# A change to a kernel

A Trainium2 kernel in raw Bass. Each change is traced through the code before it is run; then its result is given, and at the end why.

## The inputs

From the reference program:

~~~python
D_MODEL = 1024
BATCH = 1
SEQ = 1024
DEPTH = 2
DEC_BATCH = 1
DEC_SEQ = 64
PAST_LEN = 512
CHUNK = 64
QBLK = 128
N_A = DEPTH // 2
N_B = DEPTH - N_A
H_A = 8
DK_A = 64
DV_A = 2 * DK_A
QA = H_A * 2 * DK_A
H_B = 16
KV_B = 4
G_B = H_B // KV_B
DH_B = 64
D_FF = 2816
CONV_W = 3
PLE_DIM = 256
N_BUCKETS = 32
MAX_DIST = 128
EPS = 1e-6
NEG = -1e30
kernel_name = "yoco_diffattn_fox_stream_step"
_drawn_inputs = setup_inputs
def setup_inputs(seed: int = 0) -> dict:
    key = jax.random.key(seed)
    ks = jax.random.split(key, 32)
    def nrm(k, shape, scale):
        return jax.random.normal(k, shape, jnp.float32) * scale
    D = D_MODEL
    return {
        'x_prompt': nrm(ks[0], (BATCH, SEQ, D), 1.0),
        'x_sample': nrm(ks[1], (DEC_BATCH, DEC_SEQ, D), 1.0),
        'p_prompt': nrm(ks[2], (DEPTH, BATCH, SEQ, PLE_DIM), 1.0),
        'p_sample': nrm(ks[3], (DEPTH, DEC_BATCH, DEC_SEQ, PLE_DIM), 1.0),
        'cache_a_k': nrm(ks[4], (N_A, DEC_BATCH, H_A, PAST_LEN, 2 * DK_A), 1.0),
        'cache_a_v': nrm(ks[5], (N_A, DEC_BATCH, H_A, PAST_LEN, DV_A), 1.0),
        'cache_b_k': nrm(ks[6], (DEC_BATCH, KV_B, PAST_LEN, DH_B), 1.0),
        'cache_b_v': nrm(ks[7], (DEC_BATCH, KV_B, PAST_LEN, DH_B), 1.0),
        'cache_b_logf': jax.nn.log_sigmoid(nrm(ks[8], (DEC_BATCH, H_B, PAST_LEN), 1.0) + 2.0),
        'state_ffn_conv': nrm(ks[9], (DEPTH, DEC_BATCH, CONV_W - 1, 2 * D_FF), 1.0),
        'attn_norm': 1.0 + nrm(ks[10], (DEPTH, D), 0.01),
        'w_qkv_a': nrm(ks[11], (N_A, D, 3 * QA), D ** -0.5),
        'lambda_qk': nrm(ks[12], (N_A, 4, DK_A), 0.1),
        'subln_a': 1.0 + nrm(ks[13], (N_A, DV_A), 0.01),
        'w_o_a': nrm(ks[14], (N_A, H_A * DV_A, D), (H_A * DV_A) ** -0.5),
        'rel_bias': nrm(ks[15], (N_BUCKETS, H_A), 0.5),
        'kv_norm': 1.0 + nrm(ks[16], (D,), 0.01),
        'w_kvf_b': nrm(ks[17], (D, 2 * KV_B * DH_B + H_B), D ** -0.5),
        'b_f': 2.0 + nrm(ks[18], (H_B,), 0.1),
        'w_q_b': nrm(ks[19], (N_B, D, H_B * DH_B), D ** -0.5),
        'w_o_b': nrm(ks[20], (N_B, H_B * DH_B, D), (H_B * DH_B) ** -0.5),
        'ffn_norm': 1.0 + nrm(ks[21], (DEPTH, D), 0.01),
        'w_ffn_in': nrm(ks[22], (DEPTH, D, 2 * D_FF), D ** -0.5),
        'ffn_conv_w': nrm(ks[23], (DEPTH, CONV_W, 2 * D_FF), CONV_W ** -0.5),
        'ffn_conv_b': nrm(ks[24], (DEPTH, 2 * D_FF), 0.01),
        'w_ffn_out': nrm(ks[25], (DEPTH, D_FF, D), D_FF ** -0.5),
        'ple_norm': 1.0 + nrm(ks[26], (DEPTH, D), 0.01),
        'w_ple_gate': nrm(ks[27], (DEPTH, D, D), D ** -0.5),
        'w_ple_proj': nrm(ks[28], (DEPTH, PLE_DIM, D), PLE_DIM ** -0.5),
        'final_norm': 1.0 + nrm(ks[29], (D,), 0.01),
    }
def setup_inputs(seed=0):
    import zlib
    import numpy as np
    out = dict(_drawn_inputs(seed))
    spreads = {}
    factors = {'cache_b_logf': 28.199,
     'attn_norm': 4.536,
     'subln_a': 7.956,
     'kv_norm': 23.065,
     'ffn_norm': 5.054,
     'ffn_conv_b': 7.19,
     'ple_norm': 64.0,
     'final_norm': 34.438,
     'cache_a_k': 8.0,
     'cache_a_v': 8.0,
     'cache_b_k': 3.498,
     'cache_b_v': 5.118,
     'b_f': 3.295}
    for name, (base, spread) in spreads.items():
        noise = np.random.default_rng([zlib.crc32(name.encode()), seed]).standard_normal(out[name].shape)
        drawn = base * np.exp(spread * noise) if base else spread * noise
        out[name] = __import__('jax').numpy.asarray(drawn.astype(out[name].dtype))
    for name, factor in factors.items():
        out[name] = (out[name] * factor).astype(out[name].dtype)
    return out
~~~

## The kernel

This version passes the check below. Parts that the changes do not touch are left out, as marked.

~~~python
from contextlib import ExitStack
import numpy as np
import concourse.bass as bass
from concourse import mybir
F32 = mybir.dt.float32
F32R = mybir.dt.float32r
ALU = mybir.AluOpType
ACT = mybir.ActivationFunctionType
AX = mybir.AxisListType
P = 128
D = 1024
KT = D // P
TP, TS = 1024, 64
T = TP + TS
PAST = 512
DFF = 2816
NFF = DFF // P
NU = 2 * NFF
# ... lines 19 to 26 left out
NK = TP + PAST + TS
RELW = 384
CHUNK = 1024
A_CHUNKS, A_JOBS = 8, 6 * 2 + 2 * 11
F_GROUPS = NFF // 2
F_CHUNKS, F_JOBS = 4 + 2, 8 + 22
# ... lines 33 to 35 left out
def plan():
    at, c, g = {}, 0, 0
    for name, dc, dg in (
        ("A", 4 * A_CHUNKS, 4 * A_JOBS),
        ("F0", F_GROUPS * F_CHUNKS, F_GROUPS * F_JOBS),
# ... lines 41 to 43 left out
        ("F1", F_GROUPS * F_CHUNKS, F_GROUPS * F_JOBS),
        ("P1", P_CHUNKS, P_JOBS),
    ):
        at[name] = (c, g)
        c, g = c + dc, g + dg
    at["end"] = (c, g)
    return at
# ... lines 51 to 62 left out
ADDS = {"A": 0, "F0": 96, "B": 96 + 24 * F_GROUPS, "F1": 192 + 24 * F_GROUPS}
GS = {"A": group_starts("A"), "B": group_starts("B")}
# ... lines 65 to 72 left out
def program(nc, x_prompt, x_sample, p_prompt, p_sample, cache_a_k, cache_a_v, cache_b_k, cache_b_v,
# ... lines 74 to 77 left out
    at = plan()
    ctx = ExitStack()
    with ctx:
# ... lines 81 to 89 left out
        w_raw = [place(W0 + CHUNK * s, [P, CHUNK]) for s in range(2)]
        w_hi = [place(W0 + CHUNK * (2 + s), [P, CHUNK], F32R) for s in range(2)]
        w_lo = [place(W0 + CHUNK * (4 + s), [P, CHUNK], F32R) for s in range(2)]
        C0 = W0 + 6 * CHUNK
# ... lines 94 to 111 left out
        zero = small[:, 26:27]
# ... lines 113 to 155 left out
        bias_hi = place(PA + 7552 + T, [P, 256], F32R)
        bias_lo = place(PA + 7808 + T, [P, 256], F32R)
        osq = place(PA + 8064 + T, [P, P])
        END = PA + 8192 + T
        q_both = place(S0, [P, 2, T], F32R)
        q_pick = place(S0 + 2 * T, [P, 2, T], F32R)
        k_twice = place(S0 + 4 * T, [P, NK], F32R)
        k_gates = place(S0 + 6784, [P, NK], F32R)
        v_both = place(S0 + 6784 + NK, [P, 13, P], F32R)
        PB = S0 + 6784 + NK + 13 * P
        bT_hi = place(PB, [P, 2, 512], F32R)
        bT_lo = place(PB + 1024, [P, 2, 512], F32R)
        p_b = [[place(PB + 2048 + 2048 * s + 1024 * m, [P, 1024]) for m in range(2)] for s in range(2)]
        p_b.append([place(S0 + 4 * T + NK, [P, 768]), place(PB + 6144 + 2 * T, [P, 768])])
        vb_raw = place(PB + 4096, [P, 13, DHB])
        kdup = place(PB + 2048, [P, 13, P])
        o_rawb = place(PB + 6144, [P, 2, T])
        ff_hi = [place(S0 + 4 * T * b, [P, 2, T], F32R) for b in range(2)]
        ff_lo = [place(S0 + 4 * T * b + 2 * T, [P, 2, T], F32R) for b in range(2)]
        ubuf = [place(S0 + 8 * T + 1096 * s, [P, T + 4]) for s in range(2)]
        cg = place(S0 + 8 * T + 2192, [P, T + 2])
        cv = place(S0 + 8 * T + 2192 + 1096, [P, T + 2])
        sig = place(S0 + 8 * T + 2192 + 2192, [P, T + 2])
        ffr = place(S0 + 8 * T + 2192 + 2192, [P, T + 2])
        tail_rows = place(S0 + 8 * T, [88, 2, P])
        ptok = place(S0 + 4 * T, [P, 9, PLE])
        pj = place(S0 + 4 * T, [P, KT, T])
        gate = place(S0 + 12 * T, [P, 3, 384])
        kvtok = place(S0, [P, 4, 9, P])
        kvraw = [place(S0 + 4608 + T * s, [P, T]) for s in range(2)]
        F0 = S0 + 6784 + NK
        fb = [place(F0 + T * s, [16, T]) for s in range(6)]
        c_first = place(F0 + T, [16, NK], F32R)
        lcat = place(N0 + 2 * T, [16, PAST + TS])
        yb = place(H0, [P, KT, T])
        ytok = [place(S0 + 1024 * s, [P, D]) for s in range(4)]
        assert 4 * max(END, N0 + 4 * T, PB + 6144 + 2 * T + 768) + base <= nc.sbuf_usable_end, (
            4 * max(END, N0 + 4 * T) + base, nc.sbuf_usable_end)
        ps = ctx.enter_context(nc.psum_tensor("ps", [P, 8, 512], F32))
        psf = ps[:, :, :].rearrange("p a b -> p (a b)")
        rel_dram = nc.dram_tensor("rel_rows_dram", [P, 8, RELW], F32, kind="Internal")
        def sem(name):
            return ctx.enter_context(nc.semaphore(name))
        rows_loaded, consts_loaded = sem("rows_loaded"), sem("consts_loaded")
        rows_turned, rows_kept = sem("rows_turned"), sem("rows_kept")
        rel_widened, rel_made, rel_copied, rel_stored = sem("rel_widened"), sem("rel_made"), sem("rel_copied"), sem("rel_stored")
        setup_v, setup_a, setup_g = sem("setup_v"), sem("setup_a"), sem("setup_g")
        ident_loaded, tok_loaded = sem("ident_loaded"), [sem(f"tok_loaded{s}") for s in range(4)]
        x_turned, x_kept = sem("x_turned"), sem("x_kept")
        w_loaded = [sem("w_loaded0"), sem("w_loaded1")]
        w_high, w_split = sem("w_high"), sem("w_split")
        gemm_done, chunk_done = sem("gemm_done"), sem("chunk_done")
        sq_done, acc_done, mean_done, rstd_done = sem("sq_done"), sem("acc_done"), sem("mean_done"), sem("rstd_done")
        hn_done, hh_done, hl_done = sem("hn_done"), sem("hh_done"), sem("hl_done")
        q_high, qkv_kept = sem("q_high"), sem("qkv_kept")
        k_high, k_low, v_high, v_low = sem("k_high"), sem("k_low"), sem("v_high"), sem("v_low")
        side_loaded, side_high, side_low = sem("side_loaded"), sem("side_high"), sem("side_low")
        bias_masked = sem("bias_masked")
        k_stored, v_stored = sem("k_stored"), sem("v_stored")
        t_done, t_high, t_free = sem("t_done"), sem("t_high"), sem("t_free")
        s_done, max_done, exp_done = sem("s_done"), sem("max_done"), sem("exp_done")
        rz_done, ratio_done, diff_done = sem("rz_done"), sem("ratio_done"), sem("diff_done")
        pv_done, o_done, osq_done, orstd_done, on_done = sem("pv_done"), sem("o_done"), sem("osq_done"), sem("orstd_done"), sem("on_done")
        ot_done, ot_kept = sem("ot_done"), sem("ot_kept")
        act_high, act_low = sem("act_high"), sem("act_low")
        add_done = sem("add_done")
        u_kept, pad_set, conv_step, sig_done = sem("u_kept"), sem("pad_set"), sem("conv_step"), sem("sig_done")
        gated, ff_made, ff_high, ff_low = sem("gated"), sem("ff_made"), sem("ff_high"), sem("ff_low")
        tail_turned, tail_kept, conv_stored = sem("tail_turned"), sem("tail_kept"), sem("conv_stored")
        p_loaded, p_turned, p_high, p_low = sem("p_loaded"), sem("p_turned"), sem("p_high"), sem("p_low")
        pj_kept, gate_done, gated_pj = sem("pj_kept"), sem("gate_done"), sem("gated_pj")
        kvf_kept, kv_stored, lf_step_v, lf_step_a, lf_loaded, lf_stored = (
            sem("kvf_kept"), sem("kv_stored"), sem("lf_step_v"), sem("lf_step_a"), sem("lf_loaded"), sem("lf_stored"))
        tail_set, pad_done, ple_added = sem("tail_set"), sem("pad_done"), sem("ple_added")
        pick_made, gates_cleared, q_paired, picked = sem("pick_made"), sem("gates_cleared"), sem("q_paired"), sem("picked")
        scaled0, scaled1 = sem("scaled0"), sem("scaled1")
        o_half, o_first = sem("o_half"), sem("o_first")
        ln_done, oln_done = sem("ln_done"), sem("oln_done")
        c_high, c_low = sem("c_high"), sem("c_low")
        y_turned, y_kept_v, y_kept_a = sem("y_turned"), sem("y_kept_v"), sem("y_kept_a")
        y_stored = [sem(f"y_stored{s}") for s in range(4)]
        G_ATTN, G_FFN, G_PLE, G_KV, G_FIN = 0, 16, 32, 48, 56
        NORMS = [(G_ATTN, 1), (G_FFN, 1), (G_PLE, 1), (G_KV, 1), (G_ATTN + 8, 0), (G_FFN + 8, 1), (G_PLE + 8, 1),
                 (G_FIN, 1)]
        STATS = [sum(s for _, s in NORMS[:n]) for n in range(8)]
        def reg(i, per, const):
            return i * per + const
        def unit_counts(kind, i, u):
            if kind == "A":
                return dict(
                    first=isinstance(i, int) and u == 0, s=lambda k: reg(i, 36, 18 * u + k), n=lambda k: reg(i, 18, 9 * u + k),
                    T=lambda k: reg(i, 2 * T_A, T_A * u + 8 + k), H=lambda k: reg(i, 2 * H_A_, H_A_ * u + 2 + k),
                    V=lambda k: reg(i, 2 * NG["A"], NG["A"] * u + k))
            t0, h0, v0, nb = 8 * T_A + T_KVF, 8 * H_A_, 8 * NG["A"], NG["B"]
            return dict(
                first=False, b=lambda k: reg(i, 18, 9 * u + k), s=lambda k: reg(i, 36, 144 + 18 * u + k), n=lambda k: reg(i, 18, 72 + 9 * u + k),
                T=lambda k: reg(i, T_B, t0 + 4 + nb * u + k), H=lambda k: reg(i, T_B, h0 + 4 + nb * u + k),
                V=lambda k: reg(i, 2 * nb, v0 + nb * u + k))
        block = ctx.enter_context(nc.Block())
        @block.sync
        def _(sp):
            for src, r in ((attn_norm, G_ATTN), (ffn_norm, G_FFN), (ple_norm, G_PLE)):
# ... lines 258 to 267 left out
            def load_chunk(c, i, per, dst, src):
                if not (isinstance(i, int) and i == 0 and c < 2):
                    sp.wait_ge(w_split, reg(i, per, c - 1))
                sp.dma_start(dst, src).then_inc(w_loaded[c % 2], 16)
            def columns_chunk(c, i, per, w, n0, n=P):
                dst = w_raw[c % 2][:, :].rearrange("p (k n) -> p k n", n=P)[:, :, 0:n]
                load_chunk(c, i, per, dst, w.rearrange("(k p) n -> p k n", p=P)[:, :, bass.ds(n0, n)])
            def rows_chunk(c, i, per, w, r0, half):
                dst = w_raw[c % 2][:, :].rearrange("p (k n) -> p k n", n=512)
                src = w.rearrange("(k p) n -> p k n", p=P)[:, bass.ds(r0, 2), 512 * half:512 * half + 512]
                load_chunk(c, i, per, dst, src)
# ... lines 279 to 283 left out
                    rows_chunk(6 + half, i, A_CHUNKS, w_o_a[0], reg(i, 2, 0), half)
            mixer_a(0)
            with sp.Fori(1, 4) as i:
                mixer_a(i)
            def ffn(l):
                c0 = at[f"F{l}"][0]
                def up(c, i, j):
                    for kt in range(2):
                        for half in range(2):
                            columns_chunk(c + 2 * kt + half, i, 12, w_ffn_in[l],
                                          reg(i, 256 * j[0], 256 * j[1] + 128 * kt + DFF * half))
                def down(c, i, j):
                    for half in range(2):
                        rows_chunk(c + half, i, 12, w_ffn_out[l], reg(i, 2 * j[0], 2 * j[1]), half)
                up(c0, 0, (0, 0))
                with sp.Fori(0, 5) as i:
                    up(c0 + 4, i, (2, 1))
                    down(c0 + 8, i, (2, 0))
                    up(c0 + 10, i, (2, 2))
                    down(c0 + 14, i, (2, 1))
                down(c0 + 64, 0, (0, 10))
            def ple(l):
                c0 = at[f"P{l}"][0]
                for half in range(2):
                    rows_chunk(c0 + half, 0, 0, w_ple_proj[l], 0, half)
                with sp.Fori(0, 4) as i:
                    for u in range(2):
                        columns_chunk(c0 + 2 + u, i, 2, w_ple_gate[l], reg(i, 256, 128 * u))
            ffn(0)
            ple(0)
            c0 = at["K"][0]
            columns_chunk(c0, 0, 0, w_kvf_b, 512, 16)
            for n in range(4):
                columns_chunk(c0 + 1 + n, 0, 0, w_kvf_b, 128 * n)
            c0 = at["B"][0]
            with sp.Fori(0, 4) as i:
                for u in range(2):
                    columns_chunk(c0 + u, i, B_CHUNKS, w_q_b[0], reg(i, 256, 128 * u))
                for half in range(2):
                    rows_chunk(c0 + 2 + half, i, B_CHUNKS, w_o_b[0], reg(i, 2, 0), half)
            ffn(1)
            ple(1)
        @block.gpsimd
        def _(pool):
            pool.memset(mean_w, 1.0 / D).then_inc(setup_g, 1)
            pool.memset(zero, 0.0).then_inc(setup_g, 1)
            pool.memset(eps_col, EPS * DVA).then_inc(setup_g, 1)
# ... lines 331 to 352 stand in the diff
                pe.matmul(out, a_hi, b_hi, start=start, stop=False, skip_group_check=True)
                pe.matmul(out, a_hi, b_lo, start=False, stop=False, skip_group_check=True)
                return pe.matmul(out, a_lo, b_hi, start=False, stop=stop, skip_group_check=True)
            def column_jobs(c, i, per, before=None, first_h=None, segments=(0, 1, 2)):
                slot = c % 2
                if 0 in segments:
                    pe.wait_ge(w_split, reg(i, per, c + 1))
                for s in segments:
                    a, n = SEGS[s]
                    if before is not None:
                        before(s)
                    for k in range(KT):
                        if first_h is not None:
                            pe.wait_ge(hl_done, first_h + KT * s + k + 1)
                        m = three(ps[:, s, 0:n], w_hi[slot][:, 128 * k:128 * k + 128],
                                  w_lo[slot][:, 128 * k:128 * k + 128], h_hi[:, k, a:a + n], h_lo[:, k, a:a + n],
                                  k == 0, k == KT - 1)
                    m.then_inc(gemm_done if s < 2 else chunk_done, 1)
            def row_jobs(c, i, per, hi, lo, freed, jobs_before, always=False, ready=None):
                for half in range(2):
                    slot = (c + half) % 2
                    pe.wait_ge(w_split, reg(i, per, c + half + 1))
                    for n in range(4):
                        for s, (a, w) in enumerate(SEGS):
                            j = 12 * half + 3 * n + s
                            if j >= 4 or always:
                                pe.wait_ge(freed, jobs_before(j - 3))
                            if ready is not None and j < 3:
                                ready(s)
                            out = ps[:, 4 + j % 4, 0:w]
                            for k in range(2):
                                cc = 512 * k + 128 * n
                                m = three(out, w_hi[slot][:, cc:cc + 128], w_lo[slot][:, cc:cc + 128],
                                          hi[:, k, a:a + w], lo[:, k, a:a + w], k == 0, k == 1)
                            m.then_inc(gemm_done if j % 12 < 11 else chunk_done, 1)
            def norm(n):
                if not NORMS[n][1]:
                    return
                pe.wait_ge(acc_done, 7 * (STATS[n] + 1))
                for s, (a, w) in enumerate(SEGS):
                    pe.matmul(ps[:, s, 0:w], mean_w[:, :], acc[:, a:a + w], start=True, stop=True).then_inc(mean_done, 1)
            pe.wait_ge(ident_loaded, 16)
            for b in range(9):
                rows = P if b < 8 else TS
                pe.wait_ge(tok_loaded[b % 4], 16 * (b // 4 + 1))
                for half in range(2):
                    g = 2 * b + half
# ... lines 400 to 428 left out
            def scores_a(t, m, uc):
# ... lines 430 to 439 left out
                for c0, c1, kh, kl, kc in pieces:
# ... lines 441 to 444 left out
                    first = max(0, width - (256 if t < 8 else 192))
                    b0, b1 = max(c0, first), c1
                    if b0 < b1:
                        o = 256 - width
                        for part in (bias_hi, bias_lo):
                            last = pe.matmul(psf[:, s0 + b0:s0 + b1], ident_r[:, :], part[:, b0 + o:b1 + o],
                                             start=False, stop=part is bias_lo, skip_group_check=True)
                last.then_inc(s_done, 1)
            def next_queries(uc, following, t):
                if following is not None and 9 <= t <= 11:
                    c, i, per = following
                    column_jobs(c, i, per, lambda s: pe.wait_ge(exp_done, uc["s"](17 if s < 2 else 18)),
                                segments=(t - 9,))
            def attention_a(uc, following):
                def values(t, g):
                    k = GS["A"][t] + g
                    if g == 0 and (t or not uc["first"]):
# ... lines 462 to 464 left out
                    for b, (_, vi, r) in enumerate(groups[g]):
                        v = vc[r:P, vi - 9] if vi >= 9 else v_a[r:P, vi]
                        for part in (aT_hi, aT_lo):
                            mm = pe.matmul(ps[:, 6, 0:256], part[r:P, k % 2, 128 * b:128 * b + 128],
                                           v.rearrange("p a d -> p (a d)"), start=g == 0 and b == 0 and part is aT_hi,
                                           stop=g == len(groups) - 1 and b == len(groups[g]) - 1 and part is aT_lo,
# ... lines 471 to 492 left out
            def turn_output(t, uc):
                pe.wait_ge(on_done, uc["n"](t + 1))
                if t or not uc["first"]:
                    pe.wait_ge(ot_kept, uc["n"](t))
                pe.transpose(ps[:, 7, 0:P], otok[t % 2][:, :], ident[:, :]).then_inc(ot_done, 1)
            def scores_b(t, m, uc):
# ... lines 499 to 502 left out
                width, first = (128 * (t + 1), 0) if t < 8 else (PAST + TS, TP)
                for c0 in range(0, width, 512):
                    c1 = min(c0 + 512, width)
                    out = psf[:, 1024 * m + c0:1024 * m + c1]
                    pe.matmul(out, q_both[:, m, a:b], k_twice[:, first + c0:first + c1], start=True, stop=False,
                              skip_group_check=True)
                    pe.matmul(out, q_pick[:, m, a:b], k_gates[:, first + c0:first + c1], start=False, stop=c1 < width,
# ... lines 510 to 513 left out
            def attention_b(uc, following):
                def values(t, g):
# ... lines 516 to 520 left out
                    for b, (_, vi, r) in enumerate(groups[g]):
                        for part in (bT_hi, bT_lo):
                            mm = pe.matmul(ps[:, 6 + t % 2, 0:256], v_both[r:P, vi, :],
                                           part[r:P, k % 2, 256 * b:256 * b + 256],
                                           start=g == 0 and b == 0 and part is bT_hi,
                                           stop=g == len(groups) - 1 and b == len(groups[g]) - 1 and part is bT_lo,
# ... lines 527 to 553 left out
            def pair_a(i, first):
                for u in range(2):
# ... lines 556 to 562 left out
                    if u == 0:
                        column_jobs(0, i, A_CHUNKS, None, 0 if first else None)
                    if u == 0 and not first:
# ... lines 566 to 571 left out
                    pe.wait_ge(w_split, reg(i, A_CHUNKS, c + 1))
                    for s, (a, n) in enumerate(SEGS):
                        bank_free(2)(s)
                        for k in range(KT):
                            m = three(ps[:, s, 0:n], w_hi[c % 2][:, 128 * k:128 * k + 128],
                                      w_lo[c % 2][:, 128 * k:128 * k + 128], h_hi[:, k, a:a + n], h_lo[:, k, a:a + n],
                                      k == 0, k == KT - 1)
                        m.then_inc(gemm_done if s < 2 else chunk_done, 1)
# ... lines 580 to 595 left out
            with pe.Fori(1, 4) as i:
                pair_a(i, False)
            def ffn(l):
                c0 = at[f"F{l}"][0]
                u0, a0 = 3 * NU * l, ADDS[f"F{l}"]
                norm(1 if l == 0 else 5)
                def up(c, i, j, first=False):
                    for q in range(4):
                        def before(s, q=q):
                            if not (first and q == 0):
                                pe.wait_ge(u_kept, reg(i, 12 * j[0], u0 + 12 * j[1] + 3 * q + s - 2))
                        column_jobs(c + q, i, 12, before, 24 * (1 if l == 0 else 5) if (first and q == 0) else None)
                def down(c, i, j, buf):
                    pe.wait_ge(ff_low, reg(i, 2 * j[0], 2 * F_GROUPS * l + 2 * j[1] + 2))
# ... lines 610 to 612 left out
                with pe.Fori(0, 5) as i:
# ... lines 614 to 622 left out
            def ple(l):
                c0 = at[f"P{l}"][0]
# ... lines 625 to 627 left out
                pe.wait_ge(add_done, ADDS[f"F{l}"] + 24 * F_GROUPS)
# ... lines 629 to 642 left out
                with pe.Fori(0, 3) as i:
                    for q in range(2):
                        column_jobs(c0 + 4 + q, i, 2, lambda s, q=q: pe.wait_ge(gate_done, reg(i, 6, 24 * l + 3 * q + s + 4)))
            ffn(0)
            ple(0)
            norm(3)
            c0, _ = at["K"]
# ... lines 650 to 656 left out
            cb = at["B"][0]
            def group_b(i, first):
                tb = 8 * T_A + T_KVF
                for u in range(2):
# ... lines 661 to 665 left out
                    if u == 0:
                        if first:
# ... lines 668 to 672 left out
                        if not first:
# ... lines 674 to 676 left out
                        if not first:
# ... lines 678 to 680 left out
                        if first:
# ... lines 682 to 689 left out
            with pe.Fori(1, 4) as i:
                group_b(i, False)
            ffn(1)
# ... lines 693 to 705 left out
        def _(act):
            def wait_column_job(c, g, i, per_c, per_g, s):
                if s < 2:
                    act.wait_ge(gemm_done, reg(i, per_g, g + s + 1))
                else:
                    act.wait_ge(chunk_done, reg(i, per_c, c + 1))
# ... lines 712 to 728 left out
            def high_step(n, j):
                a, w = SEGS[j // KT]
                act.wait_ge(hn_done, 24 * n + j + 1)
                act.activation(h_hi[:, j % KT, a:a + w], hn[j % 5][:, 0:w], ACT.Copy).then_inc(hh_done, 1)
            def norm_high(n, h_free=None):
                if h_free is not None:
                    act.wait_ge(chunk_done, h_free)
# ... lines 736 to 756 left out
            act.activation(ident_r, ident, ACT.Copy).then_inc(setup_a, 1)
            act.activation(causal_r, causal_in, ACT.Copy).then_inc(setup_a, 1)
            act.wait_ge(x_kept, 18)
            for k in range(KT):
                square(0, k)
                act.wait_ge(rel_made, k + 1)
                act.activation(rel_rows[:, k, :], ps[:, 4 + k % 4, 0:RELW], ACT.Copy).then_inc(rel_copied, 1)
# ... lines 764 to 769 left out
            def high(kind, t, g, uc, th):
                k, per = GS[kind][t] + g, 128 if kind == "A" else 256
                n = per * len(groups_of(kind, t)[g])
# ... lines 773 to 775 left out
                act.activation(th[:, k % 2, 0:n], ps[:, 4 + k % 2, 0:n], ACT.Copy).then_inc(t_high, 1)
# ... lines 777 to 786 left out
            def queries_high_a(u, s, i):
                a, n = SEGS[s]
                wait_column_job(3 * u, 6 * u, i, A_CHUNKS, A_JOBS, s)
                act.activation(q_hi[:, a:a + n], ps[:, s, 0:n], ACT.Copy, scale=0.125).then_inc(q_high, 1)
            def attention_a(uc):
                for t in range(13):
# ... lines 793 to 812 left out
                    for g in range(len(groups_of("A", u)) if 0 <= u <= 8 else 0):
                        high("A", u, g, uc, aT_hi)
# ... lines 815 to 822 left out
            def queries_high(u, s, i):
                a, n = SEGS[s]
                c, g = at["B"]
                wait_column_job(c + u, g + 2 * u, i, B_CHUNKS, B_JOBS, s)
                for m in range(2):
                    q = act.activation(q_both[0:64, m, a:a + n], ps[64 * m:64 * m + 64, s, 0:n], ACT.Copy, scale=0.125)
                q.then_inc(q_high, 1)
                act.wait_ge(q_high, reg(i, 6, 24 + 3 * u + s + 1))
                act.activation(q_pick[0:64, :, a:a + n], q_both[0:64, :, a:a + n].bitcast(F32), ACT.Copy)\
                   .then_inc(q_paired, 1)
            def attention_b(uc):
                def output(u):
# ... lines 835 to 837 left out
                    for m in range(2):
                        o = act.activation(o_rawb[64 * m:64 * m + 64, uc["tile"], a:b],
                                           ps[0:64, 6 + u % 2, 128 * m + skip:128 * m + 128], ACT.Copy)
                    o.then_inc(o_half, 1)
                for t in range(12):
                    u, v = t - 2, t - 3
                    groups = len(groups_of("B", u)) if 0 <= u <= 8 else 0
                    if groups:
                        high("B", u, 0, uc, bT_hi)
                    if t <= 8:
                        exponentials(t, 0, uc, p_b[t % 3][0])
                    if groups > 1:
                        high("B", u, 1, uc, bT_hi)
                    if 1 <= v <= 7:
                        output(v)
                    if 1 <= t <= 9:
# ... lines 854 to 858 left out
                        act.activation(probs, probs, ACT.Copy, scale=rz[:, c:c + 1]).then_inc(scaled1, 1)
                    if t <= 8:
                        exponentials(t, 1, uc, p_b[t % 3][1])
                    for g in range(2, groups):
                        high("B", u, g, uc, bT_hi)
                    if uc["tile"] == 0 and t >= 10:
                        queries_high(1, t - 10, uc["i"])
                    if uc["tile"] == 1 and t >= 10:
                        outputs_high(t - 10, uc, o_rawb)
                    if v in (0, 8):
                        output(v)
                if uc["tile"] == 0:
                    queries_high(1, 2, uc["i"])
                else:
                    outputs_high(2, uc, o_rawb)
            def outputs_high(s, uc, src):
                a, n = SEGS[s]
                act.wait_ge(uc["made"], uc["n"](3 * s + 3))
                for k in range(2):
                    act.activation(act_hi[:, k, a:a + n], src[:, k, a:a + n], ACT.Copy).then_inc(act_high, 1)
            act.wait_ge(hl_done, 24)
            act.wait_ge(rel_stored, 16)
            act.preload_act_table_set("natural_log_exp_and_others")
            with act.Fori(0, 4) as i:
                for u in range(2):
                    uc = unit_counts("A", i, u)
                    uc["k_stored"] = reg(i, 64, 32 * u + 32)
                    uc["v"] = reg(i, 2, u + 1)
                    head = reg(i, 2, u)
                    if u == 0:
                        load_sides(head)
                        for s in range(3):
                            queries_high_a(0, s, i)
                    uc["i"] = i
                    for g in range(2):
                        act.wait_ge(t_done, uc["T"](g + 1 - 8))
                        act.activation(kc_hi[:, 256 * g:256 * g + 256], ps[:, 4 + g, 0:256], ACT.Copy).then_inc(t_high, 1)
                    act.wait_ge(bias_masked, reg(i, 2, u + 1))
                    act.activation(bias_hi, bias_raw, ACT.Copy).then_inc(side_high, 1)
                    act.activation(vc[:, :, 0, :], vc_raw, ACT.Copy).then_inc(side_high, 1)
                    for s, (a, n) in enumerate(SEGS):
                        act.wait_ge(qkv_kept, reg(i, 18, 9 * u + 3 + s + 1))
                        act.activation(k_hi[:, a:a + n], raw[:, a:a + n], ACT.Copy).then_inc(k_high, 1)
                    act.wait_ge(t_free, uc["T"](5 - 8))
                    for dram, rows, blk in ((a_k_p, (0, P), slice(0, 8)), (a_k_s, (64, P), slice(8, 9))):
                        act.dma_start(head_rows(dram[0, 0], head, blk), ktok[rows[0]:rows[1], blk, :]).then_inc(k_stored, 16)
                    act.wait_ge(t_free, uc["T"](0))
                    act.activation(v_a[:, :, 0, :], vtok, ACT.Copy).then_inc(v_high, 1)
                    for dram, rows, blk in ((a_v_p, (0, P), slice(0, 8)), (a_v_s, (64, P), slice(8, 9))):
                        act.dma_start(head_rows(dram[0, 0], head, blk), vtok[rows[0]:rows[1], blk, :]).then_inc(v_stored, 16)
                    uc["tile"], uc["made"] = u, ot_kept
                    attention_a(uc)
            def ffn(l):
                c0, g0 = at[f"F{l}"]
                u0, f0 = NU * l, NFF * l
# ... lines 914 to 921 stand in the diff
                            if s == 0 and not (first and q < 2 and l == 0):
                                act.wait_ge(conv_step, reg(i, 12 * j[0], 3 * (unit - 1)))
                            wait_column_job(c + q, g + 2 * q, i, 12, 60, s)
                            if s < 2:
                                a, n = SEGS[s]
                                act.activation(ub[:, 2 + a:2 + a + n], ps[:, s, 0:n], ACT.Copy).then_inc(u_kept, 1)
                            else:
                                if q % 2 == 0 and not (first and q == 0):
                                    tile = f0 + 2 * j[1] + q // 2 - 1
                                    high(i, 2 * j[0], tile, buf if q == 2 else 1 - buf, 1 if q == 0 else 0)
                                if q % 2 == 1:
                                    act.wait_ge(conv_step, reg(i, 12 * j[0], 3 * (unit - 1) + 3))
                                    if not (first and q == 1):
                                        act.wait_ge(ff_low, reg(i, 2 * j[0], f0 + 2 * j[1] + q // 2))
                                    act.activation(sig, cg, ACT.Sigmoid).then_inc(sig_done, 1)
                                act.activation(ub[:, 2 + 768:2 + 1024], ps[:, 2, 0:256], ACT.Copy)
                                act.activation(ub[:, 1028:1028 + TS], ps[:, 2, 256:320], ACT.Copy).then_inc(u_kept, 1)
# ... lines 939 to 945 stand in the diff
                act.wait_ge(chunk_done, c0 - 2)
                act.dma_start(ptok[:, 0:8, :], p_prompt[l, 0].rearrange("(b p) d -> p b d", p=P)).then_inc(p_loaded, 16)
                act.dma_start(ptok[0:TS, 8, :], p_sample[l, 0]).then_inc(p_loaded, 16)
                squares(n, add_done, ADDS[f"F{l}"] + 24 * (F_GROUPS - 1), 3)
                for r, dram in enumerate((conv_p, conv_s)):
                    act.wait_ge(tail_kept, 2 * l + r + 1)
                    act.dma_start(dram[l, 0].rearrange("r (n p) -> (r n) p", p=P), tail_rows[:, r, :]).then_inc(conv_stored, 16)
                for k in range(2):
                    for s, (a, w) in enumerate(SEGS):
                        act.wait_ge(p_turned, 6 * l + 3 * k + s + 1)
                        act.activation(act_hi[:, k, a:a + w], ps[:, 3 * k + s, 0:w], ACT.Copy).then_inc(p_high, 1)
                act.wait_ge(conv_stored, 32 * (l + 1))
                for s in range(3):
                    root(n, s)
                for j in range(24):
                    half = j // 12
                    if j % 12 < 11:
                        act.wait_ge(gemm_done, g0 + 11 * half + j % 12 + 1)
                    else:
                        act.wait_ge(chunk_done, c0 + half + 1)
                    a, w = SEGS[j % 3]
                    act.activation(pj[:, j // 3, a:a + w], ps[:, 4 + j % 4, 0:w], ACT.Copy).then_inc(pj_kept, 1)
                    high_step(n, j)
                for k in range(KT):
                    for s, (a, w) in enumerate(SEGS):
                        wait_column_job(c0 + 2 + k, g0 + 22 + 2 * k, 0, 0, 0, s)
                        if k:
                            act.wait_ge(gated_pj, 24 * l + 3 * k + s - 2)
                        act.activation(gate[:, s, 0:w], ps[:, s, 0:w], ACT.Sigmoid).then_inc(gate_done, 1)
                    if k:
                        act.wait_ge(ple_added, 24 * l + 3 * k)
                        square(n + 1, k - 1)
                act.wait_ge(ple_added, 24 * l + 24)
                square(n + 1, KT - 1)
            act.wait_ge(v_stored, 8 * 32)
            squares(1, add_done, 72, 3)
            norm_high(1)
            ffn(0)
            ple(0, 2)
            norm_high(3)
            act.dma_start(lcat[:, 0:PAST], cache_b_logf[0]).then_inc(lf_loaded, 16)
            act.wait_ge(lf_step_v, 1)
            act.activation(fb[2], fb[1], ACT.Exp, scale=-1.0).then_inc(lf_step_a, 1)
            act.wait_ge(lf_step_v, 2)
            act.activation(fb[4], fb[3], ACT.Ln).then_inc(lf_step_a, 1)
            def store_kv(n):
                act.wait_ge(t_free, 8 * T_A + 3 * n + 3)
# ... lines 993 to 1005 left out
            for dst in (c_first, k_gates[64:80, :]):
                act.activation(dst[:, 0:TP], fb[0][:, 0:TP], ACT.Copy, scale=-1.0).then_inc(c_high, 1)
                act.activation(dst[:, TP:NK], fb[3][:, 0:PAST + TS], ACT.Copy, scale=-1.0).then_inc(c_high, 1)
            store_kv(2)
            store_kv(3)
            norm_high(4, at["K"][0] + 5)
# ... lines 1012 to 1015 left out
            cb, gb = at["B"]
            with act.Fori(0, 4) as i:
# ... lines 1018 to 1025 left out
                for u in range(2):
# ... lines 1027 to 1029 left out
                    if u == 0:
                        act.wait_ge(side_loaded, reg(i, 144, 8 * 48 + 144))
                        for rows, blk in VB_PARTS:
                            v = act.activation(v_both[rows, blk, 0:64], vb_raw[rows, blk, :], ACT.Copy)
                        v.then_inc(side_high, 1)
                        for g, (k0, n) in enumerate(K_GROUPS):
                            act.wait_ge(t_done, uc["T"](g + 1 - 4))
                            act.activation(k_twice[:, k0:k0 + n], ps[:, 4 + g % 2, 0:n], ACT.Copy).then_inc(t_high, 1)
# ... lines 1038 to 1042 left out
            ffn(1)
# ... lines 1044 to 1046 left out
            for b in range(9):
# ... lines 1048 to 1050 left out
                act.activation(ytok[b % 4][:, 512:1024], ps[:, 4 + (2 * b + 1) % 4, :], ACT.Copy).then_inc(y_kept_a, 1)
# ... lines 1052 to 1060 left out
        def _(dve):
            def wait_column_job(c, g, i, per_c, per_g, s):
                if s < 2:
                    dve.wait_ge(gemm_done, reg(i, per_g, g + s + 1))
                else:
                    dve.wait_ge(chunk_done, reg(i, per_c, c + 1))
            def add_rows(c, g, i, per_c, per_g, between=None):
                for j in range(24):
# ... lines 1069 to 1071 left out
                    else:
                        dve.wait_ge(chunk_done, reg(i, per_c, c + half + 1))
                    a, w = SEGS[j % 3]
                    xs = x[:, j // 3, a:a + w]
                    dve.tensor_tensor(xs, xs, ps[:, 4 + j % 4, 0:w], ALU.add).then_inc(add_done, 1)
                    if between is not None:
                        between(j)
            def add_squares(n, k):
# ... lines 1080 to 1083 left out
                dve.tensor_tensor(acc, acc, sq[k % 2], ALU.add).then_inc(acc_done, 1)
# ... lines 1085 to 1121 left out
            dve.tensor_copy(rel_wide, rel_in.unsqueeze(2).broadcast_to([32, 8, P])).then_inc(rel_widened, 1)
# ... lines 1123 to 1132 left out
            dve.tensor_reduce(lsum, lam_prod.rearrange("p (a d) -> p a d", a=2), AX.X, ALU.add).then_inc(setup_v, 1)
# ... lines 1134 to 1142 left out
            def low(kind, t, g, uc, th, tl):
                k, per = GS[kind][t] + g, 128 if kind == "A" else 256
                n = per * len(groups_of(kind, t)[g])
# ... lines 1146 to 1159 left out
            def attention_a(uc, tile):
                def difference(t):
# ... lines 1162 to 1170 left out
                    dve.scalar_tensor_tensor(probs[:, 0, 0:n], probs[:, 1, 0:n], ratio[:, t % 2:t % 2 + 1],
                                             probs[:, 0, 0:n], ALU.mult, ALU.add).then_inc(diff_done, 1)
                for t in range(13):
# ... lines 1174 to 1193 left out
                    if 0 <= u <= 8:
# ... lines 1195 to 1199 left out
                        dve.tensor_tensor(otok[u % 2], otok[u % 2], ps[:, 6, P:256], ALU.add).then_inc(o_done, 1)
# ... lines 1201 to 1204 left out
            def pick_heads(h):
                for m in range(2):
                    p = dve.tensor_copy(q_pick[64:P, m, :], pick[64:P, bass.ds(h + m, 1)].broadcast_to([64, T]))
# ... lines 1208 to 1215 left out
            def attention_b(uc, tile):
                def output(u):
# ... lines 1218 to 1220 left out
                    for m in range(2):
                        o = o_rawb[64 * m:64 * m + 64, tile, a:b]
                        last = dve.tensor_tensor(o, o, ps[64:128, 6 + u % 2, 128 * m + skip:128 * m + 128], ALU.add)
# ... lines 1224 to 1258 left out
            def outputs_low(s, uc, src):
                a, n = SEGS[s]
                for k in range(2):
                    dve.wait_ge(act_high, uc["high"](2 * s + k + 1))
                    dve.tensor_tensor(act_lo[:, k, a:a + n], src[:, k, a:a + n], act_hi[:, k, a:a + n].bitcast(F32),
                                      ALU.subtract).then_inc(act_low, 1)
            def pair_a(i, between=None):
                for u in range(2):
# ... lines 1267 to 1302 left out
                    uc["high"], uc["i"] = lambda k: reg(i, 6, k), i
# ... lines 1304 to 1306 left out
            with dve.Fori(0, 3) as i:
# ... lines 1308 to 1311 left out
            def ffn(l):
                c0, g0 = at[f"F{l}"]
                u0, f0 = NU * l, NFF * l
# ... lines 1315 to 1317 left out
                def low(i, per, tile, buf, kt):
                    dve.wait_ge(ff_high, reg(i, per, tile + 1))
                    dve.tensor_tensor(ff_lo[buf][:, kt, :], ffr[:, 0:T], ff_hi[buf][:, kt, :].bitcast(F32),
                                      ALU.subtract).then_inc(ff_low, 1)
                def filter_step(q, i, j, step):
# ... lines 1323 to 1334 left out
                    elif step == 1:
                        dve.wait_ge(pad_done, reg(i, 4 * j[0], unit + 1))
                        dve.tensor_scalar(dst, ub[:, 2:T + 4], col(88), col(132), ALU.mult, ALU.add).then_inc(conv_step, 1)
                    elif step == 2:
                        dve.wait_ge(conv_step, reg(i, 12 * j[0], 3 * unit + 1))
                        dve.scalar_tensor_tensor(dst, ub[:, 1:T + 3], col(44), dst, ALU.mult, ALU.add).then_inc(conv_step, 1)
                    else:
                        dve.wait_ge(conv_step, reg(i, 12 * j[0], 3 * unit + 2))
                        dve.scalar_tensor_tensor(dst, ub[:, 0:T + 2], col(0), dst, ALU.mult, ALU.add).then_inc(conv_step, 1)
                def gate_step(q, i, j, step):
                    tile = f0 + 2 * j[1] + q // 2
# ... lines 1346 to 1354 left out
                def up(i, j, buf, tiles, first=False):
                    for q in range(tiles):
                        filter_step(q, i, j, 0)
                        if q % 2 == 0 and not (first and q == 0):
                            low(i, 2 * j[0], f0 + 2 * j[1] + q // 2 - 1, buf if q == 2 else 1 - buf, 1 if q == 0 else 0)
# ... lines 1360 to 1372 left out
                with dve.Fori(0, 5) as i:
# ... lines 1374 to 1377 left out
                low(0, 0, f0 + NFF - 1, 0, 1)
# ... lines 1379 to 1383 left out
            def ple(l, n):
                c0, g0 = at[f"P{l}"]
# ... lines 1386 to 1393 left out
                def sums(i, first=False):
                    for q in range(2):
                        for s, (a, w) in enumerate(SEGS):
# ... lines 1397 to 1402 left out
                            dve.tensor_tensor(xn, xn, pn, ALU.add).then_inc(ple_added, 1)
                        if not first:
                            dve.wait_ge(sq_done, reg(i, 2, 8 * st + q))
                            dve.wait_ge(acc_done, reg(i, 2, 7 * st + q - 2))
                            dve.tensor_tensor(acc, acc, sq[(q + 1) % 2], ALU.add).then_inc(acc_done, 1)
                sums(0, True)
                with dve.Fori(1, 4) as i:
                    sums(i)
                add_squares(n + 1, KT - 1)
            ffn(0)
            ple(0, 2)
            normalise(3)
            ck, gk = at["K"]
            for s, (a, w) in enumerate(SEGS):
                wait_column_job(ck, gk, 0, 0, 0, s)
                dve.tensor_scalar(fb[0][:, a:a + w], ps[0:16, s, 0:w], bf_col, None, ALU.add).then_inc(kvf_kept, 1)
# ... lines 1419 to 1433 left out
            dve.tensor_scalar(fb[3], fb[2], 1.0, None, ALU.add).then_inc(lf_step_v, 1)
# ... lines 1435 to 1437 left out
            dve.scalar_tensor_tensor(fb[5], fb[1], 0.0, fb[1], ALU.is_equal, ALU.add).then_inc(lf_step_v, 1)
# ... lines 1439 to 1449 left out
            dve.tensor_tensor(fb[5], fb[5], fb[1], ALU.add).then_inc(lf_step_v, 1)
# ... lines 1451 to 1457 left out
            dve.tensor_tensor_scan(fb[0][:, 0:TP], one[0:16].broadcast_to([16, TP]), fb[5][:, 0:TP], 0.0, ALU.mult,
                                   ALU.add).then_inc(lf_step_v, 1)
            dve.tensor_tensor_scan(fb[3][:, 0:PAST + TS], one[0:16].broadcast_to([16, PAST + TS]), lcat, 0.0, ALU.mult,
                                   ALU.add).then_inc(lf_step_v, 1)
# ... lines 1462 to 1471 left out
            dve.tensor_tensor(pick, ident[:, 64:80], ident[:, 96:112], ALU.add).then_inc(pick_made, 1)
            dve.wait_ge(pick_made, 1)
            dve.wait_ge(kv_stored, 256)
            cb, gb = at["B"]
            def group_b(i, between=None):
                for u in range(2):
                    uc = unit_counts("B", i, u)
                    uc["picks"], uc["high"] = reg(i, 4, 2), lambda k: reg(i, 6, 24 + k)
# ... lines 1480 to 1496 left out
            with dve.Fori(0, 3) as i:
# ... lines 1498 to 1501 left out
            ffn(1)
# ... lines 1503 to 1526 left out
def shape_constants():
    rel = np.arange(RELW) - 255
    n = np.abs(rel)
    large = 8 + sum((n * n >= (64 << j)).astype(np.int64) for j in range(1, 8))
# ... lines 1531 to 1550 left out
~~~

## The check

Each version is built for the chip and then run in the instruction-level simulator with its race detector on. The run must end, and the outputs must be finite and agree with the reference within bounds. A version can fail by a data race, a semaphore race, a deadlock, NaN or inf, wrong values, a read of memory that it has not written, or a refusal by the build. The simulator fills memory that was never written with NaN and refuses most reads of bytes that still belong to an earlier tile. The race detector takes semaphore waits and drains, with what follows from them, as order. Queue order serves between TensorE's matmuls and transposes, except in the row-tile case below; on another engine it does not order a compute instruction's write after an earlier compute instruction's read, whatever the distance. It also counts as data races, when nothing orders them, two engines on one PSUM bank and 32-partition quadrant, reads included; two matmuls from different row tiles of one tiling mode into one bank and quadrant; and two Pool instructions in which different Q7 cores both read or both write the same 16 partitions, the cores being counted from each operand's start partition. A wait on an engine's compute instruction covers its earlier compute instructions. Most reads of SBUF or PSUM bytes last written under another tensor's name are refused, padding included.

## Change 1, to the kernel above

~~~diff
--- before.py
+++ after.py
@@ -331,22 +331,31 @@
             pool.memset(eps_mean, EPS).then_inc(setup_g, 1)
             pool.memset(one, 1.0).then_inc(setup_g, 1)
             pool.wait_ge(setup_g, 5)
-            def split(slot, loads, before, c):
-                pool.wait_ge(w_loaded[slot], loads)
-                if before is not None:
-                    pool.wait_ge(chunk_done, before)
-                pool.tensor_tensor(w_hi[slot], w_raw[slot], zero.broadcast_to([P, CHUNK]), ALU.add).then_inc(w_high, 1)
-                pool.wait_ge(w_high, c)
+            def split(c, i=0, per=0, high=True):
+                slot = c % 2
+                if high:
+                    pool.wait_ge(w_loaded[slot], reg(i, 8 * per, 16 * (c // 2 + 1)))
+                    if c >= 2:
+                        pool.wait_ge(chunk_done, reg(i, per, c - 1))
+                    pool.tensor_tensor(w_hi[slot], w_raw[slot], zero.broadcast_to([P, CHUNK]), ALU.add).then_inc(w_high, 1)
+                pool.wait_ge(w_high, reg(i, per, c + 1))
                 pool.tensor_tensor(w_lo[slot][:, :], w_raw[slot][:, :], w_hi[slot][:, :].bitcast(F32),
                                    ALU.subtract).then_inc(w_split, 1)
-            split(0, 16, None, 1)
-            split(1, 16, None, 2)
-            split(0, 32, 1, 3)
-            total = at["end"][0]
-            assert (total - 3) % 2 == 0
-            with pool.Fori(0, (total - 3) // 2) as i:
-                split(1, i * 16 + 32, i * 2 + 2, i * 2 + 4)
-                split(0, i * 16 + 48, i * 2 + 3, i * 2 + 5)
+            def splits(first, end, high=True):
+                pairs = (end - first) // 2
+                with pool.Fori(0, pairs) as i:
+                    split(first, i, 2, high)
+                    split(first + 1, i, 2, high)
+                if (end - first) % 2:
+                    split(end - 1, high=high)
+            f0, f1, f_chunks = at["F0"][0], at["F1"][0], F_GROUPS * F_CHUNKS
+            split(0)
+            split(1)
+            splits(2, f0 + 1)
+            splits(f0 + 1, f0 + f_chunks, False)
+            splits(f0 + f_chunks, f1 + 1)
+            splits(f1 + 1, f1 + f_chunks, False)
+            splits(f1 + f_chunks, at["end"][0])
         @block.tensor
         def _(pe):
             def three(out, a_hi, a_lo, b_hi, b_lo, start, stop):
@@ -914,8 +923,14 @@
                 def high(i, per, tile, buf, kt):
                     act.wait_ge(ff_made, reg(i, per, tile + 1))
                     act.activation(ff_hi[buf][:, kt, :], ffr[:, 0:T], ACT.Copy).then_inc(ff_high, 1)
+                def weights_high(c, i):
+                    slot = c % 2
+                    act.wait_ge(w_loaded[slot], reg(i, 96, 16 * (c // 2 + 1)))
+                    act.wait_ge(chunk_done, reg(i, 12, c - 1))
+                    act.activation(w_hi[slot], w_raw[slot], ACT.Copy).then_inc(w_high, 1)
                 def up(c, g, i, j, buf, first=False):
                     for q in range(4):
+                        weights_high(c + q + 1, i)
                         unit = u0 + 4 * j[1] + q
                         ub = ubuf[q % 2]
                         for s in range(3):
@@ -939,7 +954,12 @@
                 up(c0, g0, 0, (0, 0), 0, True)
                 with act.Fori(0, 5) as i:
                     up(c0 + 4, g0 + 8, i, (2, 1), 1)
+                    weights_high(c0 + 9, i)
+                    weights_high(c0 + 10, i)
                     up(c0 + 10, g0 + 38, i, (2, 2), 0)
+                    weights_high(c0 + 15, i)
+                    weights_high(c0 + 16, i)
+                weights_high(c0 + 65, 0)
                 high(0, 0, f0 + NFF - 1, 0, 1)
             def ple(l, n):
                 c0, g0 = at[f"P{l}"]
~~~

### Trace

1. The diff, hunk by hunk.
   - Pool: `split(slot, loads, before, c)` becomes `split(c, i, per, high)`. It touches `w_raw`, `w_hi`, `w_lo`, `w_loaded`, `chunk_done`, `w_high`, `w_split`.
   - Pool: the single loop over chunks becomes `splits` over five ranges. The ranges inside F0 and F1 run with `high=False`.
   - Activation, `ffn`: new `weights_high(c, i)` writes `w_hi[slot]` from `w_raw[slot]` and increments `w_high`. It is called before each of the four units of `up`.
   - Activation, `ffn` body: further calls for chunks c0+9, c0+10, c0+15, c0+16 in the loop, and c0+65 after it.

2. Chunk coverage. A has 4 * 8 = 32 chunks, so f0 = 32, and F0 holds 11 * 6 = 66 chunks, 32 to 97. Pool does both halves for 0, 1 and `splits(2, 33)`: 15 pairs for 2 to 31, then the odd tail 32. `splits(33, 98, False)` takes 32 pairs, 33 to 96, and the tail 97.
   On Activation, the first `up` gives c0+1 to c0+4. Trip i=0 gives c0+5 to c0+8, then 9 and 10, then 11 to 14, then 15 and 16. Trip i=2 gives c0+29 to c0+40. Trip i=4 ends at c0+64, and the last call gives c0+65. Every chunk from 33 to 97 is made once, in order, and Pool resumes at 98.

3. Load counts. `reg(i, 96, 16 * (c // 2 + 1))` advances 12 chunks per trip, six per slot, and 6 * 16 = 96. In Pool, `8 * per` with per = 2 is 16 per pair. Tail 32 waits for `w_loaded[0]` at 16 * 17 = 272, which is the 17th load of slot 0. These agree.

4. Operands. `w_hi[slot]` is F32R and `w_raw[slot]` is F32, both [P, 1024] in SBUF. Activation Copy into F32R is the form already used for `bias_hi` and `h_hi`, and the Trainium skill lists SBUF as writable by ScalarE. No new memory is placed. Closed.

5. Is `w_hi` overwritten while still read? `weights_high(c)` waits `chunk_done` at c-1, which means chunk c-2 of that slot has finished on TensorE. TensorE began it only after `w_split` reached c-1, an increment on Pool's subtraction of c-2. So both readers are done.
   The raw buffer closes as well: `load_chunk` for c+2 waits `w_split` at c+1, and Pool's subtraction of c waited for the Activation copy through `w_high`. With `high=False`, Pool's write of `w_lo` and read of `w_raw` inherit the load and `chunk_done` waits through the same semaphore.

6. Can Activation block TensorE? At unit q it waits for chunk c+q-1 before copying c+q+1, and only then evacuates c+q. Chunk c+q-1 was evacuated by the preceding unit, so it can finish.
   For c0+10, chunk c0+8 must finish. That is `down` of group 0, which needs `ff_low` for its second tile. Activation's `high` for that tile sits in `up(c0 + 4)` at q == 0, before the new call. The additions that free banks 4 to 7 are on VectorE; the inner lines of its gate steps are left out, but the `sig` copies for the current group have already been issued.
   For c0+65, chunk c0+63 must finish; it belongs to group 9. The final `high` is needed only by chunk c0+64, so placing it after `weights_high(c0 + 65, 0)` makes no cycle. No hang is found.

7. Who increments `w_high`? Formerly Pool alone; now Pool and Activation share one counter. Each handover must be ordered. On the way back, Pool's high of chunk 98 follows its own `wait_ge(w_high, 98)`, met only after Activation's increment for chunk 97. That handover closes.

8. The way in, at chunks 32 and 33. Pool's last high in the first range is chunk 32:
   `pool.tensor_tensor(w_hi[slot], w_raw[slot], ...).then_inc(w_high, 1)` makes the value 33, then `pool.wait_ge(w_high, 33)`.
   Activation's first is `weights_high(33, 0)`: `w_loaded[1]` at 16 * 17 = 272, `chunk_done` at 32, then an increment of `w_high`. Does anything put Activation's increment after Pool's for chunk 32?
   - `chunk_done` at 32 says chunk 31 is finished, hence `w_split` at 32. That covers Pool through chunk 31 only.
   - The load of chunk 33 waits `w_split` at c-1 = 32, again only chunk 31.
   - `w_split` at 33, which would cover chunk 32, is awaited by TensorE in `column_jobs(f0)` and by the load of chunk 34. Activation waits for neither before the copy.

9. Could earlier Activation code supply the order? Before `ffn(0)` stand `squares(1, add_done, 72, 3)` and `norm_high(1)`, the latter fed by VectorE through `hn_done`. Those need the sums of region A and TensorE's `norm(1)`. `norm(1)` comes before TensorE's first `up`, so it precedes the wait for `w_split` at 33. Some inner lines of `norm_high` are left out, but the printed `high_step` waits only on `hn_done`.
   Inside `up`, the call `weights_high(c + q + 1, i)` stands ahead of `wait_column_job(c + q, ...)`. The first wait that would imply chunk 32 is split therefore comes one line too late.

10. Consequence. With `w_high` at 32, either Pool's increment for chunk 32 or Activation's for chunk 33 can bring it to 33. If Activation's lands first, Pool's wait passes on the wrong increment and Pool subtracts a `w_hi[0]` whose write has not been confirmed complete. The Trainium skill's page on GPSIMD says consecutive Pool instructions are not a barrier between cores and that completion is signalled through the semaphore, so queue order does not replace that wait.
    In time, Pool will usually be far ahead because the whole norm lies between. The detector counts only waits and drains as order, and none orders these two increments.

11. F1 repeats it: Pool makes chunk f1, Activation makes f1+1 after `chunk_done` at f1, and no printed Activation wait covers the split of f1. The values inside the ranges have a single incrementing engine and are sound.

12. Weighing. Counts, buffer reuse, operands and progress hold. The fault is the shared counter `w_high` at entry to each FFN: Pool's wait for 33 can be met by two engines' unordered increments. A data race on `w_hi[0]` would follow only from that early pass, and numbers would probably be right on the usual timing. The forecast is a semaphore race, met first at chunk 32.

Verdict before the run: it fails with a semaphore race (chance of passing: 13 in 100).

### Result

The version failed with a semaphore race.

~~~text
SemaphoreRace: Activation (I-12121) increments semaphore 120:w_high from 33 to 34 and is not ordered after Pool (I-678)'s wait for it >= 33, which can be met by Pool (I-676) (incremented it to 33) and also by this update: on hardware the wait may pass after either.
~~~

## Trying a fix

Step 8 found this fault. I-676 is Pool's high copy of chunk 32, which takes `w_high` to 33; I-678 is the wait for 33 behind it; I-12121 is the copy of chunk 33 on Activation, from `weights_high`. The repair must order Activation's entry into each FFN behind Pool's wait, in F1 too.

~~~diff
--- before.py
+++ after.py
@@ -952,4 +952,5 @@
                                 act.activation(ub[:, 2 + 768:2 + 1024], ps[:, 2, 0:256], ACT.Copy)
                                 act.activation(ub[:, 1028:1028 + TS], ps[:, 2, 256:320], ACT.Copy).then_inc(u_kept, 1)
+                act.wait_ge(w_split, c0 + 1)
                 up(c0, g0, 0, (0, 0), 0, True)
                 with act.Fori(0, 5) as i:
~~~

`w_split` at c0 + 1 comes from Pool's subtraction of chunk c0, which follows its wait for `w_high` at c0 + 1. Every increment by Activation then follows that wait, in both FFNs. Pool needs no later Activation work to reach this count, so no cycle arises. Later increments inside a range come from Activation alone, and the handover back was already closed. The main risk is a hang hidden in left-out VectorE lines; it looks small. Chance of passing: 84 in 100.

The patched version passed the check.

The run confirms that the one wait clears the race without a hang; the patched version was not run on a chip. The patch cures the fault at both FFN entries, giving up only the overlap of Activation's copy of chunk c0+1 with Pool's copy and subtraction of chunk c0. The try says the repair "must order" Activation's entry behind Pool's wait; ordering it after the increments that wait counts, Pool's own, would also do.

## Why change 1 failed

The rule is that an update which could also meet a wait for at least a count must be ordered after that wait, or after the increments that the wait counted. The message gives the first half; the second also makes such an update safe.

Before the change Pool alone incremented `w_high`, and each of its increments came after its own previous wait, so queue order on one engine was enough.

On a chip the harm is unclear. An early pass would let Pool subtract before the completion of its own `w_hi[0]` write is confirmed. The Trainium skill's GPSIMD page warns of stale reads across different cores. Here write and read cover the same partitions with the same start, a case that warning does not reach.

The trace in hindsight. The forecast was right. Step 8 decided it.

Step 6 says the final `high` "is needed only by chunk c0+64". `down(c0 + 64, 0, (0, 10))` covers c0+64 and c0+65; there is still no cycle, as `weights_high(c0 + 65, 0)` needs only c0+63. The step also says that chunk c+q-1 "was evacuated by the preceding unit". At q == 0 of `up(c0 + 10)` that chunk is c0+9, and at q == 0 of `up(c0 + 4)` in every trip after the first it is the previous trip's c0+15. Both are `down` chunks, whose sums VectorE's additions take out of PSUM; the patched version keeps these calls and did not hang.

Step 10 says "queue order does not replace that wait" from a page sentence about different cores. Here each core reads what it wrote, so the conclusion does not follow from that sentence.

Step 9 rested partly on left-out lines of `norm_high`; the message settles that they give no order. Its "one line too late" is not literal: `wait_column_job(c + q, ...)` stands several lines below the call, inside the loop over `s`. Step 11's second handover, at F1, is not in the message; the patched version orders it by the same line, since `ffn(l)` takes its own c0.

To carry over. To carry over: when part of a producer's work moves to another engine while the semaphore stays shared, check at each handover that the new engine's first increment is ordered after every wait on it, by whichever engine, that this increment could also meet, or after the increments which that wait counts, and not merely after an earlier chunk.
